# A change to a kernel

A Trainium2 kernel in raw Bass. Each change is traced through the code before it is run; then its result is given, and at the end why.

## The inputs

From the reference program:

~~~python
D_MODEL = 1024
BATCH = 1
SEQ = 256
DEPTH = 2
DIFF_HEADS = 4
DIFF_HEAD_DIM = 64
DIFF_V_DIM = 2 * DIFF_HEAD_DIM
DIFF_WIDTH = DIFF_HEADS * DIFF_V_DIM
WIN_HEADS = 8
WIN_KV_HEADS = 2
WIN_GROUP = WIN_HEADS // WIN_KV_HEADS
WIN_HEAD_DIM = 64
WIN_WIDTH = WIN_HEADS * WIN_HEAD_DIM
WINDOW = 128
BLOCK = 128
REL_BUCKETS = 32
REL_MAX_DIST = 128
TOTAL_HEADS = DIFF_HEADS + WIN_HEADS
C_DQ = DIFF_HEADS * 2 * DIFF_HEAD_DIM
C_DK = DIFF_HEADS * 2 * DIFF_HEAD_DIM
C_DV = DIFF_WIDTH
C_WQ = WIN_WIDTH
C_WK = WIN_KV_HEADS * WIN_HEAD_DIM
C_WV = WIN_KV_HEADS * WIN_HEAD_DIM
C_GATE = 2 * D_MODEL
IN_COLS = C_DQ + C_DK + C_DV + C_WQ + C_WK + C_WV + C_GATE
IN_SPLITS = (C_DQ, C_DQ + C_DK, C_DQ + C_DK + C_DV, C_DQ + C_DK + C_DV + C_WQ,
             C_DQ + C_DK + C_DV + C_WQ + C_WK, C_DQ + C_DK + C_DV + C_WQ + C_WK + C_WV)
N_GROUPS = 4
EXPERTS_PER_GROUP = 8
N_EXPERTS = N_GROUPS * EXPERTS_PER_GROUP
TOP_K = 2
EXPERT_HIDDEN = 512
MOE_BLOCK = 128
RMS_EPS = 1e-6
def setup_inputs(seed: int = 0) -> dict:
    key = jax.random.key(seed)
    ks = jax.random.split(key, 20)
    def nrm(k, shape, s):
        return jax.random.normal(k, shape, jnp.float32) * s
    L, D, F, E = DEPTH, D_MODEL, EXPERT_HIDDEN, N_EXPERTS
    return {
        'x': nrm(ks[0], (BATCH, SEQ, D), 1.0),
        'w_in': nrm(ks[1], (L, D, IN_COLS), D ** -0.5),
        'diff_lambda': nrm(ks[2], (L, 4, DIFF_HEAD_DIM), 0.1),
        'diff_subln': 1.0 + nrm(ks[3], (L, DIFF_V_DIM), 0.02),
        'win_sink': nrm(ks[4], (L, WIN_HEADS), 0.5),
        'w_branch_diff': nrm(ks[5], (L, DIFF_WIDTH, D), DIFF_WIDTH ** -0.5),
        'w_branch_win': nrm(ks[6], (L, WIN_WIDTH, D), WIN_WIDTH ** -0.5),
        'w_out': nrm(ks[7], (L, D, D), D ** -0.5),
        'rel_bias': nrm(ks[8], (REL_BUCKETS, TOTAL_HEADS), 0.5),
        'norm_mix': 1.0 + nrm(ks[9], (L, D), 0.02),
        'norm_ffn': 1.0 + nrm(ks[10], (L, D), 0.02),
        'w_router_group': nrm(ks[11], (L, D, N_GROUPS), D ** -0.5),
        'b_router_group': nrm(ks[12], (L, N_GROUPS), 0.01),
        'w_router_expert': nrm(ks[13], (L, D, E), D ** -0.5),
        'b_router_expert': nrm(ks[14], (L, E), 0.01),
        'w_exp_gate': nrm(ks[15], (L, E, D, F), D ** -0.5),
        'w_exp_up': nrm(ks[16], (L, E, D, F), D ** -0.5),
        'w_exp_down': nrm(ks[17], (L, E, F, D), F ** -0.5),
        'norm_final': 1.0 + nrm(ks[18], (D,), 0.02),
    }
def setup_inputs(seed=0):
    import zlib
    import numpy as np
    out = dict(_drawn_inputs(seed))
    spreads = {}
    factors = {'win_sink': 8.0, 'b_router_group': 2.926, 'norm_final': 8.506, 'b_router_expert': 3.342}
    for name, (base, spread) in spreads.items():
        noise = np.random.default_rng([zlib.crc32(name.encode()), seed]).standard_normal(out[name].shape)
        drawn = base * np.exp(spread * noise) if base else spread * noise
        out[name] = __import__('jax').numpy.asarray(drawn.astype(out[name].dtype))
    for name, factor in factors.items():
        out[name] = (out[name] * factor).astype(out[name].dtype)
    return out
~~~

## The kernel

This version passes the check below. Parts that the changes do not touch are left out, as marked.

~~~python
import math
from contextlib import ExitStack
import concourse.bass as bass
import numpy as np
from concourse import mybir
F32 = mybir.dt.float32
I32 = mybir.dt.int32
U32 = mybir.dt.uint32
ALU = mybir.AluOpType
ACT = mybir.ActivationFunctionType
AX = mybir.AxisListType
P = 128
DEPTH, S, D = 2, 256, 1024
TT = S // P
KD = D // P
DH, WH, KVH, HD = 4, 8, 2, 64
DW = DH * 2 * HD
WINDOW, BUCKETS = 128, 32
HEADS = DH + WH
GROUPS, PER_GROUP = 4, 8
E = GROUPS * PER_GROUP
F = 512
KF = F // P
SCALE = HD ** -0.5
EPS = 1e-6
NEG = -1e30
C_DQ, C_DK, C_DV, C_WQ = 0, DW, 2 * DW, 3 * DW
C_WKV = 4 * DW
C_GATE = C_WKV + 2 * KVH * HD
IN_COLS = C_GATE + 2 * D
REL = 2 * S - 1
SPAN = 3 * P
RING = 6
UNITS_MIX = 12
QUAD = 4
QUADS = E // QUAD
UNITS_QUAD = 3 * QUAD
UNITS_LAYER = UNITS_MIX + QUADS * UNITS_QUAD
TURNS_MIX = UNITS_MIX // RING
TURNS_QUAD = UNITS_QUAD // RING
TURNS_LAYER = UNITS_LAYER // RING
SLOTS = 32
ROUNDS = S // SLOTS
ITEMS = DH + WH // 2
GATE_TILES = 2 * KD
RG = 8
RW = RG + E
X_LOADED = 3
QKV_OUT = 17
QKV_ACT = (QKV_OUT + 1) // 2
QKV_DVE = QKV_OUT // 2
ADDS_MIX = 2 * TT
ADDS_LAYER = ADDS_MIX + QUADS * 2 * TT
DVE_STEPS_MIX = 54
DVE_STEPS_QUAD = 1
T_ID, T_TRI, T_ONES, T_IOTA = 0, P, 2 * P, 3 * P
T_GROUP = T_IOTA + S
T_LI = T_GROUP + E
T_OMLI = T_LI + DEPTH
T_W = T_OMLI + DEPTH
def lambda_init(layer):
    return 0.8 - 0.6 * math.exp(-0.3 * layer)
# ... lines 63 to 89 left out
def build(nc, A, out):
    ds = bass.ds
    with ExitStack() as ctx:
        def sb(name, shape, dt=F32):
            return ctx.enter_context(nc.sbuf_tensor(name, shape, dt))
        def pb(name, shape):
            return ctx.enter_context(nc.psum_tensor(name, shape, F32))
        def sem(name):
            return ctx.enter_context(nc.semaphore(name))
        ring = sb("ring", [P, RING, 8, 512])
        wkv = sb("wkv", [P, KD, 2 * KVH * HD])
        tab = sb("tab", [P, T_W])
        bias_t = sb("bias_t", [P, HEADS, SPAN])
        gain_mix = sb("gain_mix", [P, D])
        gain_ffn = sb("gain_ffn", [P, D])
        sub_g = sb("sub_g", [P, DEPTH])
        sinks = sb("sinks", [P, DEPTH, WH])
# ... lines 107 to 109 left out
        b_r = sb("b_r", [P, DEPTH, RW])
        relx = sb("relx", [BUCKETS + 1, HEADS])
        eps_c = sb("eps_c", [P, 1])
        x = sb("x", [P, TT, D])
        h = sb("h", [P, TT, D])
        hT = sb("hT", [P, KD, S])
        ss = sb("ss", [P, TT])
        rs = sb("rs", [P, TT])
# ... lines 118 to 142 left out
        cnt = sb("cnt", [1, E], I32)
        def view(name, tensor, start, shape, rows=P):
            pattern = "p " + " ".join("abcd"[:len(tensor.shape) - 1]) + " -> p (" + " ".join("abcd"[:len(tensor.shape) - 1]) + ")"
            flat = tensor[...].rearrange(pattern) if len(tensor.shape) > 2 else tensor[...]
            flat = flat[0:rows, start:start + math.prod(shape)]
            if len(shape) == 1:
                return flat
            names = "abcd"[:len(shape)]
            return flat.rearrange("p (" + " ".join(names) + ") -> p " + " ".join(names),
                                  **dict(zip(names, shape)))
        p_s = view("p_s", h, 0, (2, 2, TT, S))
        osq = view("osq", wkv, 0, (DH, S))
        aT = view("aT", wkv, DH * S, (2, TT, S))
        mtmp = view("mtmp", wkv, DH * S, (2, 2, S))
        mT = gates[:, 0, :, :]
        junk = odT[:, :, :].rearrange("p a b -> p (a b)")
        lamp = view("lamp", owT, 0, (DEPTH, 4, HD))
# ... lines 160 to 180 left out
        psS = pb("psS", [P, 2, 512])
        psT = pb("psT", [P, 2, 512])
        psO = pb("psO", [P, 2, 512])
        scratch = nc.dram_tensor("bias_scratch", (HEADS, 2 * S), F32)
        bias_src_in = sem("bias_src_in")
        tab_in = sem("tab_in")
        const_in = sem("const_in")
        x_in = sem("x_in")
        slot_in = [sem(f"slot_in{i}") for i in range(RING)]
        experts_free = sem("experts_free")
        wkv_in = sem("wkv_in")
        wkv_free = sem("wkv_free")
        gain_mix_in = sem("gain_mix_in")
        gain_ffn_in = sem("gain_ffn_in")
        gain_free = sem("gain_free")
# ... lines 196 to 202 left out
        eps_ready = sem("eps_ready")
        x_added = sem("x_added")
        squared = sem("squared")
        root_ready = sem("root_ready")
        h_ready = sem("h_ready")
# ... lines 208 to 219 left out
        aT_psum = sem("aT_psum")
        aT_ready = sem("aT_ready")
# ... lines 222 to 230 left out
        wout_done = sem("wout_done")
# ... lines 232 to 240 left out
        dve_step = sem("dve_step")
# ... lines 242 to 259 left out
        sp_marks = sem("sp_marks")
        pe_marks = sem("pe_marks")
        act_marks = sem("act_marks")
        dve_marks = sem("dve_marks")
        y_ready = sem("y_ready")
        y_out = sem("y_out")
        def kn(s):
            return ring[:, s, :, :]
        def kw(s):
            return ring[:, s, :, :].rearrange("p k n -> p (k n)").rearrange("p (k n) -> p k n", k=KF)
        BIAS_SRC, CONSTS = 3, 4
        block = ctx.enter_context(nc.Block())
        @block.sync
        def _(sp):
            sp.dma_start(x[:, :, :], A["x"].rearrange("b (t p) d -> p (b t) d", p=P)).then_inc(x_in, 16)
            MIX_PROJ = QKV_OUT + GATE_TILES
            proj_last = [4, 8, 13, QKV_OUT] + [QKV_OUT + 4 * (i + 1) for i in range(4)]
            with sp.Fori(0, DEPTH) as l:
                def expert(index, odd, i):
                    name = ("w_exp_gate", "w_exp_up", "w_exp_down")[i]
                    s = 3 * odd + i
                    order = "o (k p) n -> p (o k) n" if i == 2 else "o (p k) n -> p (o k) n"
                    return sp.dma_start(kw(s) if i == 2 else kn(s), A[name].rearrange("l e a b -> (l e) a b")[
                        ds(index, 1), :, :].rearrange(order, p=P)).then_inc(slot_in[s], 16)
                sp.wait_ge(gain_free, l * 2 + 1)
                sp.dma_start(gain_mix[:, :], A["norm_mix"][ds(l, 1), :].broadcast_to((P, D))).then_inc(gain_mix_in, 16)
                sp.dma_start(gain_ffn[:, :], A["norm_ffn"][ds(l, 1), :].broadcast_to((P, D))).then_inc(gain_ffn_in, 16)
                cols = [C_DQ, C_DK, C_DV, C_WQ] + [C_GATE + 512 * i for i in range(4)]
                for u, c in enumerate(cols):
                    if u < RING:
                        sp.wait_ge(experts_free, l * E + (u // 3 + 1))
                        sp.sem_inc(sp_marks, 1)
                    else:
                        sp.wait_ge(proj_done, l * MIX_PROJ + proj_last[u - RING])
                    sp.dma_start(kn(u % RING), A["w_in"][ds(l, 1), :, c:c + 512].rearrange(
                        "o (k p) n -> p (o k) n", p=P)).then_inc(slot_in[u % RING], 16)
                    if u == 1:
                        sp.wait_ge(wkv_free, l + 1)
                        sp.dma_start(wkv[:, :, :], A["w_in"][ds(l, 1), :, C_WKV:C_GATE].rearrange(
                            "o (k p) n -> p (o k) n", p=P)).then_inc(wkv_in, 16)
                for u, name in ((8, "w_branch_diff"), (9, "w_branch_win")):
                    sp.wait_ge(proj_done, l * MIX_PROJ + proj_last[u - RING])
                    sp.dma_start(kw(u % RING), A[name][ds(l, 1), :, :].rearrange(
                        "o (k p) n -> p (o k) n", p=P)).then_inc(slot_in[u % RING], 16)
                for u, c in ((10, 0), (11, 512)):
                    sp.wait_ge(proj_done, l * MIX_PROJ + proj_last[u - RING])
                    sp.dma_start(kn(u % RING), A["w_out"][ds(l, 1), :, c:c + 512].rearrange(
                        "o (k p) n -> p (o k) n", p=P)).then_inc(slot_in[u % RING], 16)
                sp.wait_ge(proj_done, l * MIX_PROJ + proj_last[6])
                expert(l * E, 0, 0)
                sp.wait_ge(proj_done, l * MIX_PROJ + proj_last[7])
                expert(l * E, 0, 1)
                sp.wait_ge(branch_done, l * KD + KD)
                expert(l * E, 0, 2)
                expert(l * E + 1, 1, 0)
                sp.wait_ge(wout_done, l * 2 * TT + 2 * TT - 1)
                expert(l * E + 1, 1, 1)
                sp.wait_ge(wout_done, l * 2 * TT + 2 * TT)
                expert(l * E + 1, 1, 2)
                with sp.Fori(0, E // 2 - 1) as pair:
                    for odd in range(2):
                        index = sp.snap(l * E + pair * 2 + (2 + odd))
                        sp.wait_ge(experts_free, l * E + pair * 2 + (2 + odd + 1))
                        sp.sem_inc(sp_marks, 1)
                        for i in range(3):
                            expert(index, odd, i)
            sp.wait_ge(gain_free, DEPTH * 2 + 1)
            sp.dma_start(gain_mix[:, :], A["norm_final"].unsqueeze(0).broadcast_to((P, D))).then_inc(gain_mix_in, 16)
            out_v = out.rearrange("b (t p) d -> p (b t) d", p=P)
            for t in range(TT):
                sp.wait_ge(y_ready, t + 1)
                sp.dma_start(out_v[:, t, :], h[:, t, :]).then_inc(y_out, 16)
            sp.wait_ge(y_out, TT * 16)
        @block.gpsimd
        def _(pool):
            pool.memset(eps_c[:, :], EPS).then_inc(eps_ready, 1)
            pool.memset(w_r[:, :, :, GROUPS:RG], 0.0).then_inc(router_pad, 1)
            pool.memset(b_r[:, :, GROUPS:RG], NEG).then_inc(router_pad, 1)
            pool.wait_ge(bias_row_sb, 1)
            pool.dma_start(scratch.ap()[:, 0:REL], f_sb).then_inc(bias_out, 16)
            pool.wait_ge(bias_out, 16)
            pool.dma_start(bias_t[:, :, :], bass.AP(scratch, 0, [[1, P], [2 * S, HEADS], [1, SPAN]])).then_inc(bias_in, 16)
            for l in range(DEPTH):
                pool.dma_start(w_r[:, l, :, 0:GROUPS],
                               A["w_router_group"][l].rearrange("(p k) n -> p k n", p=P)).then_inc(router_in, 16)
                pool.dma_start(w_r[:, l, :, RG:RW],
                               A["w_router_expert"][l].rearrange("(p k) n -> p k n", p=P)).then_inc(router_in, 16)
            pool.dma_start(b_r[:, :, 0:GROUPS],
                           A["b_router_group"].unsqueeze(0).broadcast_to((P, DEPTH, GROUPS))).then_inc(router_in, 16)
        @block.tensor
        def _(pe):
# ... lines 351 to 353 left out
            def transposes(l, norm, t):
                pe.wait_ge(h_ready, l * (2 * TT) + (norm * TT + t + 1))
                dst = psT if t == 0 else psO
                for b in range(2):
                    for k in range(4):
                        i = pe.transpose(dst[:, b, k * P:(k + 1) * P], h[:, t, (4 * b + k) * P:(4 * b + k + 1) * P], ident)
                    i.then_inc(hT_psum, 1)
            def hT_copied(l, norm, t):
                pe.wait_ge(hT_act, l * (2 * TT) + (norm * TT + t + 1))
                pe.wait_ge(hT_dve, l * (2 * TT) + (norm * TT + t + 1))
            def proj_bank_free(l, n):
                m = n - 2
                if m < 0:
                    return
                if m < QKV_OUT and m % 2:
                    pe.wait_ge(proj_dve, l * QKV_DVE + (m // 2 + 1))
                else:
                    done = m // 2 + 1 if m < QKV_OUT else QKV_ACT + m - QKV_OUT + 1
                    pe.wait_ge(proj_act, l * (QKV_ACT + GATE_TILES) + done)
            def slot_loaded(l, u):
                pe.wait_ge(slot_in[u % RING], l * (16 * TURNS_LAYER) + 16 * (u // RING + 1))
            def feature_tile(l, n, w):
                proj_bank_free(l, n)
                for k in range(KD):
                    i = pe.matmul(psA[:, n % 2, 0:S], w[:, k, :], hT[:, k, :], start=(k == 0), stop=(k == KD - 1))
                return i.then_inc(proj_done, 1)
            def token_tile(l, n, t, w, width):
                proj_bank_free(l, n)
                for k in range(KD):
                    i = pe.matmul(psA[:, n % 2, 0:width], hT[:, k, t * P:(t + 1) * P], w[:, k, :],
                                  start=(k == 0), stop=(k == KD - 1))
                return i.then_inc(proj_done, 1)
            def scores(l, i):
                if i:
                    pe.wait_ge(scores_read, l * ITEMS + i)
                for t in range(TT):
                    for c in range(2):
                        r = slice(HD * c, HD * c + HD)
                        if i < DH:
                            qm, km = qkT[r, i, :], qkT[r, DH + i, :]
                        else:
                            j = i - DH
                            qm, km = qkT[r, 8 + j, :], kdup[r, 2 * j // (WH // KVH), :]
                        m = pe.matmul(psS[:, c, t * S:(t + 1) * S], qm[:, t * P:(t + 1) * P], km, start=True, stop=True)
                m.then_inc(scores_done, 1)
            def attend(l, i):
                pe.wait_ge(a_ready, l * ITEMS + (i + 1))
                if i:
                    pe.wait_ge(aT_ready, l * ITEMS + i)
                comps = 1 if i < DH else 2
                for c in range(comps):
                    for kt in range(TT):
                        for qt in range(TT):
                            m = pe.transpose(psT[:, c, kt * S + qt * P:kt * S + (qt + 1) * P],
                                             p_s[:, i % 2, c, qt, kt * P:(kt + 1) * P], ident)
                m.then_inc(aT_psum, 1)
                pe.wait_ge(aT_ready, l * ITEMS + (i + 1))
                if i:
                    pe.wait_ge(o_ready, l * ITEMS + i)
                for kt in range(TT):
                    for c in range(comps):
                        if i < DH:
                            o, v = psO[:, 0, 0:S], dv[:, kt, i * P:(i + 1) * P]
                        else:
                            kv = 2 * (i - DH) // (WH // KVH)
                            o, v = psO[HD * c:HD * c + HD, 0, 0:S], wv[:, kt, kv * HD:(kv + 1) * HD]
                        m = pe.matmul(o, v, aT[:, c, kt, :], start=(kt == 0), stop=(kt == TT - 1))
                m.then_inc(av_done, 1)
            def sum_squares(l, pair):
                pe.wait_ge(o_squared, l * DH + 2 * pair + 2)
                if pair:
                    pe.wait_ge(oss_root, l * 2 + 1)
                pe.matmul(psO[:, 1, :], ones, osq[:, 2 * pair:2 * pair + 2, :].rearrange("p a b -> p (a b)"),
                          start=True, stop=True).then_inc(oss_done, 1)
            def expert_up(x_cols, s):
                for k in range(KD):
                    for g in range(4):
                        m = pe.matmul(psT[SLOTS * g:SLOTS * (g + 1), 0, 0:2 * P], x_cols(k),
                                      ring[:, s:s + 2, k, g * P:(g + 1) * P], start=(k == 0), stop=(k == KD - 1))
                return m
            def expert_down(s):
                for j in range(KF):
                    for g in range(4):
                        m = pe.matmul(psT[SLOTS * g:SLOTS * (g + 1), 1, 0:S], hidT[:, SLOTS * j:SLOTS * (j + 1)],
                                      kw(s)[:, j, g * S:(g + 1) * S], start=(j == 0), stop=(j == KF - 1))
                return m
            over = pe.alloc_register("over_rounds_pe")
            pe.reg_mov(over, 0)
            with pe.Fori(0, DEPTH) as l:
# ... lines 443 to 469 left out
                for i in range(ITEMS):
                    u = 4 + i // 2
                    if i % 2 == 0:
                        slot_loaded(l, u)
                    for c in range(2):
                        col = (2 * i + c) % 4 * P
                        m = feature_tile(l, n, kn(u % RING)[:, :, col:col + P])
                        n += 1
                    if i + 1 < ITEMS:
                        scores(l, i + 1)
                    attend(l, i)
                    if i in (2, 4):
                        sum_squares(l, i // 2 - 1)
# ... lines 483 to 495 left out
                def wout(t, half):
                    slot_loaded(l, 10 + half)
                    if t:
                        pe.wait_ge(x_added, l * ADDS_LAYER + (X_LOADED + half + 1))
                    for k in range(KD):
                        m = pe.matmul(psS[:, half, :], mT[:, k, t * P:(t + 1) * P], kn((10 + half) % RING)[:, k, :],
                                      start=(k == 0), stop=(k == KD - 1))
                    m.then_inc(wout_done, 1)
                def router(t):
                    hT_copied(l, 1, t)
                    for k in range(KD):
                        m = pe.matmul(psA[:, t, 0:RW], hT[:, k, t * P:(t + 1) * P],
                                      w_r[:, ds(l, 1), k, :].rearrange("p o n -> p (o n)"), start=(k == 0), stop=(k == KD - 1))
                    m.then_inc(logits_done, 1)
# ... lines 510 to 528 left out
                with pe.Fori(0, QUADS) as q:
# ... lines 530 to 542 left out
                    for j in range(QUAD):
# ... lines 544 to 550 left out
                        expert_up(lambda k: xg[:, k, SLOTS * j:SLOTS * (j + 1)], s).then_inc(gu_done, 1)
                        pe.wait_ge(hid_ready, lq * QUAD + (j + 1))
                        pe.transpose(psO[:, 0, 0:P], hid[:, :], ident).then_inc(hidT_psum, 1)
                        pe.wait_ge(hidT_ready, lq * QUAD + (j + 1))
                        pe.wait_ge(slot_in[s + 2], l * (16 * TURNS_LAYER) + q * (16 * TURNS_QUAD) + loaded)
                        expert_down(s + 2).then_inc(down_done, 1)
                        count = pe.value_load(cnt[0:1, ds(q * QUAD + j, 1)], min_val=0, max_val=S)
                        with pe.If(count > SLOTS):
                            pe.wait_ge(ys_dve, lq * QUAD + (j + 1))
                            pe.wait_ge(ys_act, lq * QUAD + (j + 1))
# ... lines 561 to 587 left out
                                    pe.nop()
                                with pe.Else():
                                    pe.nop()
                            pe.nop()
                        with pe.Else():
                            pe.nop()
                        pe.wait_ge(down_done, lq * QUAD + (j + 1))
                        pe.sem_inc(experts_free, 1)
                    pe.wait_ge(wT_ready, lq + 1)
                    pe.wait_ge(ys_dve, lq * QUAD + QUAD)
                    pe.wait_ge(ys_act, lq * QUAD + QUAD)
                    for t in range(TT):
                        for half in range(2):
                            if t:
                                pe.wait_ge(x_added, l * ADDS_LAYER + q * (2 * TT) + (ADDS_MIX + X_LOADED + 1 + half))
                            pe.matmul(psA[:, half, :], wT[:, t * P:(t + 1) * P], ys[:, half * 512:(half + 1) * 512],
                                      start=True, stop=True).then_inc(comb_done, 1)
        @block.scalar
        def _(act):
            def square_rows(l, norm, added):
                for t in range(TT):
                    act.wait_ge(x_added, added + 2 * t)
                    act.activation(junk, x[:, t, :], ACT.Square, accum_out=ss[:, t:t + 1]).then_inc(squared, 1)
                    act.wait_ge(squared, l * (2 * TT) + (norm * TT + t + 1))
                    act.activation(rs[:, t:t + 1], ss[:, t:t + 1], ACT.Sqrt, bias=eps_c[:, :], scale=1.0 / D).then_inc(root_ready, 1)
            def copy_hT(l, norm, t):
                act.wait_ge(hT_psum, l * 8 + (norm * 4 + 2 * t + 1))
                src = psT if t == 0 else psO
                act.activation(hT[:, 0:4, t * P:(t + 1) * P], src[:, 0, :].rearrange("p (k s) -> p k s", k=4),
                               ACT.Copy).then_inc(hT_act, 1)
# ... lines 618 to 628 left out
                        m = act.activation(sinkexp[:, b, 2 * c:2 * c + 2], nmx[:, b, 2 * c:2 * c + 2], ACT.Exp,
                                           bias=sinks[:, ds(l, 1), hd + c])
                m.then_inc(p_ready, 1)
            act.dma_start(hot, A["hot"]).then_inc(bias_src_in, 16)
            act.dma_start(relx[0:BUCKETS, :], A["rel_bias"]).then_inc(bias_src_in, 16)
            act.dma_start(relx[BUCKETS:BUCKETS + 1, :], A["window_row"]).then_inc(bias_src_in, 16)
            act.dma_start(tab[:, :], A["tables"]).then_inc(tab_in, 16)
            act.dma_start(lamp[:, :, :, :],
                          A["diff_lambda"].unsqueeze(0).broadcast_to((P, DEPTH, 4, HD))).then_inc(const_in, 16)
            act.dma_start(sub_g[:, :], A["diff_subln"].rearrange("l p -> p l"), allow_slow_non_contiguous=True).then_inc(const_in, 16)
            act.dma_start(sinks[:, :, :], A["win_sink"].unsqueeze(0).broadcast_to((P, DEPTH, WH))).then_inc(const_in, 16)
            act.dma_start(b_r[:, :, RG:RW],
                          A["b_router_expert"].unsqueeze(0).broadcast_to((P, DEPTH, E))).then_inc(const_in, 16)
            act.wait_ge(x_in, 16)
            act.sem_inc(x_added, X_LOADED)
            act.wait_ge(lam_sums, 1)
            act.activation(lam2[:, :, :], lam2[:, :, :], ACT.Exp).then_inc(lam_exp, 1)
            act.wait_ge(eps_ready, 1)
            over = act.alloc_register("over_rounds_act")
            act.reg_mov(over, 0)
            with act.Fori(0, DEPTH) as l:
                square_rows(l, 0, l * ADDS_LAYER + (X_LOADED - 2))
                for t in range(TT):
                    copy_hT(l, 0, t)
                outs = ([qkT[:, i, :] for i in range(8)] + [None] + [wv[:, t, :] for t in range(TT)]
# ... lines 654 to 664 left out
                for i in range(ITEMS):
                    exps(l, i)
                    for c in range(2):
                        n = QKV_OUT + 2 * i + c
                        g = 2 * i + c
                        act.wait_ge(proj_done, l * (QKV_OUT + GATE_TILES) + (n + 1))
                        act.activation(gates[:, g // KD, g % KD, :], psA[:, n % 2, 0:S], ACT.Tanh, scale=0.5).then_inc(proj_act, 1)
                    comps = 1 if i < DH else 2
                    act.wait_ge(aT_psum, l * ITEMS + (i + 1))
                    act.activation(aT[:, 0:comps, :, :].rearrange("p c t s -> p c (t s)"), psT[:, 0:comps, :],
                                   ACT.Copy).then_inc(aT_ready, 1)
                    if i < DH:
                        act.wait_ge(o_ready, l * ITEMS + (i + 1))
                        act.activation(osq[:, i, :], odT[:, i, :], ACT.Square).then_inc(o_squared, 1)
                    if i in (2, 4):
                        pair = i // 2 - 1
                        act.wait_ge(oss_done, l * 2 + (pair + 1))
                        act.activation(osq[:, 2 * pair:2 * pair + 2, :].rearrange("p a b -> p (a b)"), psO[:, 1, :], ACT.Sqrt,
                                       bias=eps_c[:, :], scale=1.0 / (2 * HD)).then_inc(oss_root, 1)
                square_rows(l, 1, l * ADDS_LAYER + (X_LOADED + 2))
                for t in range(TT):
                    copy_hT(l, 1, t)
                for t in range(TT):
# ... lines 688 to 730 left out
                            act.nop()
                        with act.Else():
                            act.nop()
            square_rows(DEPTH, 0, DEPTH * ADDS_LAYER + (X_LOADED - 2))
        @block.vector
        def _(dve):
            class Steps:
                def __init__(self, semaphore, base):
                    self.semaphore, self.base, self.n = semaphore, base, 0
                def then(self, ins):
                    self.n += 1
                    ins.then_inc(self.semaphore, 1)
                    dve.wait_ge(self.semaphore, self.base + self.n)
                def then_alone(self, ins):
                    self.then(ins)
                    dve.sem_inc(dve_marks, 1)
            pre = Steps(pre_step, 0)
            dve.wait_ge(bias_row, 1)
            dve.tensor_copy(f_sb, psA[0:HEADS, 0, 0:REL]).then_inc(bias_row_sb, 1)
            dve.wait_ge(tab_in, 16)
# ... lines 751 to 753 left out
                    pre.then(dve.tensor_tensor(lamp[:, l, 2 * i, :], lamp[:, l, 2 * i, :], lamp[:, l, 2 * i + 1, :], ALU.mult))
                    m = dve.tensor_reduce(lam2[:, l, i:i + 1], lamp[:, l, 2 * i, :], AX.X, ALU.add)
            m.then_inc(lam_sums, 1)
            dve.wait_ge(lam_exp, 1)
            pre.then(dve.tensor_tensor(neg_lam[:, :], lam2[:, :, 1], lam2[:, :, 0], ALU.subtract))
            pre.then(dve.tensor_tensor(neg_lam[:, :], neg_lam[:, :], tab[:, T_LI:T_LI + DEPTH], ALU.subtract))
            pre.then(dve.tensor_tensor(sub_g[:, :], sub_g[:, :], tab[:, T_OMLI:T_OMLI + DEPTH], ALU.mult))
            dve.sem_inc(experts_free, 2)
            dve.sem_inc(wkv_free, 1)
            dve.sem_inc(gain_free, 1)
            def norm_rows(l, gain, st):
                for t in range(TT):
                    dve.wait_ge(root_ready, l * (2 * TT) + (t + 1))
                    st.then(dve.reciprocal(rs[:, t:t + 1], rs[:, t:t + 1]))
                    yield dve.scalar_tensor_tensor(h[:, t, :], x[:, t, :], rs[:, t:t + 1], gain[:, :], ALU.mult, ALU.mult)
            def copy_hT(l, norm, t):
                dve.wait_ge(hT_psum, l * 8 + (norm * 4 + 2 * t + 2))
                src = psT if t == 0 else psO
                dve.tensor_copy(hT[:, 4:8, t * P:(t + 1) * P],
                                src[:, 1, :].rearrange("p (k s) -> p k s", k=4)).then_inc(hT_dve, 1)
            def backwards(head, heads, t):
                last = SPAN - 1 - (1 - t) * P
                step = SPAN if heads > 1 else 0
                return bass.AP(bias_t, head * SPAN + last, [[HEADS * SPAN, P], [step, 2], [-1, S]])
# ... lines 778 to 813 left out
            dve.reg_mov(over, 0)
            with dve.Fori(0, DEPTH) as l:
                st = Steps(dve_step, dve.snap(l * DVE_STEPS_MIX))
                dve.wait_ge(gain_mix_in, l * 16 + 16)
                for m in norm_rows(l, gain_mix, st):
                    m.then_inc(h_ready, 1)
                for t in range(TT):
                    copy_hT(l, 0, t)
                outs = ([qkT[:, i, :] for i in range(8)] + [None] + [wv[:, t, :] for t in range(TT)]
# ... lines 823 to 929 left out
                with dve.Fori(0, QUADS) as q:
# ... lines 931 to 979 left out
                    for t in range(TT):
                        for half in range(2):
                            dve.wait_ge(comb_done, lq * (2 * TT) + (2 * t + half + 1))
                            c = slice(half * 512, half * 512 + 512)
                            dve.tensor_tensor(x[:, t, c], x[:, t, c], psA[:, half, :], ALU.add).then_inc(x_added, 1)
                    dve.wait_ge(x_added, l * ADDS_LAYER + q * (2 * TT) + (ADDS_MIX + 2 * TT + X_LOADED))
                    dve.sem_inc(dve_marks, 1)
            dve.wait_ge(gain_mix_in, DEPTH * 16 + 16)
            for m in norm_rows(DEPTH, gain_mix, Steps(dve_step, DEPTH * DVE_STEPS_MIX)):
                m.then_inc(y_ready, 1)
_INS = ["x", "w_in", "diff_lambda", "diff_subln", "win_sink", "w_branch_diff", "w_branch_win", "w_out", "rel_bias",
        "norm_mix", "norm_ffn", "w_router_group", "b_router_group", "w_router_expert", "b_router_expert",
        "w_exp_gate", "w_exp_up", "w_exp_down", "norm_final"]
def kernel(**inputs):
# ... lines 994 to 997 left out
    tables, hot, window_row = shape_tables()
    for name, a in [(n, inputs[n]) for n in _INS] + [("tables", tables), ("hot", hot), ("window_row", window_row)]:
        a = np.ascontiguousarray(a)
        arrays[f"in_{name}_dram"] = a
        aps[name] = nc.dram_tensor(f"in_{name}_dram", a.shape, mybir.dt.from_np(a.dtype), kind="ExternalInput").ap()
    out = nc.dram_tensor("out_0_dram", (1, S, D), F32, kind="ExternalOutput").ap()
# ... lines 1004 to 1007 left out
~~~

## The check

Each version is built for the chip and then run in the instruction-level simulator with its race detector on. The run must end, and the outputs must be finite and agree with the reference within bounds. A version can fail by a data race, a semaphore race, a deadlock, NaN or inf, wrong values, a read of memory that it has not written, or a refusal by the build. The simulator fills memory that was never written with NaN and refuses most reads of bytes that still belong to an earlier tile.

## Change 1, to the kernel above

~~~diff
--- before.py
+++ after.py
@@ -51,7 +51,7 @@
 QKV_DVE = QKV_OUT // 2
 ADDS_MIX = 2 * TT
 ADDS_LAYER = ADDS_MIX + QUADS * 2 * TT
-DVE_STEPS_MIX = 54
+DVE_STEPS_MIX = 52
 DVE_STEPS_QUAD = 1
 T_ID, T_TRI, T_ONES, T_IOTA = 0, P, 2 * P, 3 * P
 T_GROUP = T_IOTA + S
@@ -110,6 +110,7 @@
         b_r = sb("b_r", [P, DEPTH, RW])
         relx = sb("relx", [BUCKETS + 1, HEADS])
         eps_c = sb("eps_c", [P, 1])
+        warm = sb("warm", [P, 1])
         x = sb("x", [P, TT, D])
         h = sb("h", [P, TT, D])
         hT = sb("hT", [P, KD, S])
@@ -185,9 +186,11 @@
         bias_src_in = sem("bias_src_in")
         tab_in = sem("tab_in")
         const_in = sem("const_in")
-        x_in = sem("x_in")
+        x_in = [sem(f"x_in{t}") for t in range(TT)]
         slot_in = [sem(f"slot_in{i}") for i in range(RING)]
-        experts_free = sem("experts_free")
+        gu_free = sem("gu_free")
+        down_free = sem("down_free")
+        norm_step = sem("norm_step")
         wkv_in = sem("wkv_in")
         wkv_free = sem("wkv_free")
         gain_mix_in = sem("gain_mix_in")
@@ -261,7 +264,6 @@
         pe_marks = sem("pe_marks")
         act_marks = sem("act_marks")
         dve_marks = sem("dve_marks")
-        y_ready = sem("y_ready")
         y_out = sem("y_out")
         def kn(s):
             return ring[:, s, :, :]
@@ -271,7 +273,8 @@
         block = ctx.enter_context(nc.Block())
         @block.sync
         def _(sp):
-            sp.dma_start(x[:, :, :], A["x"].rearrange("b (t p) d -> p (b t) d", p=P)).then_inc(x_in, 16)
+            for t in range(TT):
+                sp.dma_start(x[:, t, :], A["x"].rearrange("b (t p) d -> p (b t) d", p=P)[:, t, :]).then_inc(x_in[t], 16)
             MIX_PROJ = QKV_OUT + GATE_TILES
             proj_last = [4, 8, 13, QKV_OUT] + [QKV_OUT + 4 * (i + 1) for i in range(4)]
             with sp.Fori(0, DEPTH) as l:
@@ -283,11 +286,10 @@
                         ds(index, 1), :, :].rearrange(order, p=P)).then_inc(slot_in[s], 16)
                 sp.wait_ge(gain_free, l * 2 + 1)
                 sp.dma_start(gain_mix[:, :], A["norm_mix"][ds(l, 1), :].broadcast_to((P, D))).then_inc(gain_mix_in, 16)
-                sp.dma_start(gain_ffn[:, :], A["norm_ffn"][ds(l, 1), :].broadcast_to((P, D))).then_inc(gain_ffn_in, 16)
                 cols = [C_DQ, C_DK, C_DV, C_WQ] + [C_GATE + 512 * i for i in range(4)]
                 for u, c in enumerate(cols):
                     if u < RING:
-                        sp.wait_ge(experts_free, l * E + (u // 3 + 1))
+                        sp.wait_ge(down_free if u % 3 == 2 else gu_free, l * E + (u // 3 + 1))
                         sp.sem_inc(sp_marks, 1)
                     else:
                         sp.wait_ge(proj_done, l * MIX_PROJ + proj_last[u - RING])
@@ -297,6 +299,8 @@
                         sp.wait_ge(wkv_free, l + 1)
                         sp.dma_start(wkv[:, :, :], A["w_in"][ds(l, 1), :, C_WKV:C_GATE].rearrange(
                             "o (k p) n -> p (o k) n", p=P)).then_inc(wkv_in, 16)
+                    if u == 3:
+                        sp.dma_start(gain_ffn[:, :], A["norm_ffn"][ds(l, 1), :].broadcast_to((P, D))).then_inc(gain_ffn_in, 16)
                 for u, name in ((8, "w_branch_diff"), (9, "w_branch_win")):
                     sp.wait_ge(proj_done, l * MIX_PROJ + proj_last[u - RING])
                     sp.dma_start(kw(u % RING), A[name][ds(l, 1), :, :].rearrange(
@@ -319,15 +323,18 @@
                 with sp.Fori(0, E // 2 - 1) as pair:
                     for odd in range(2):
                         index = sp.snap(l * E + pair * 2 + (2 + odd))
-                        sp.wait_ge(experts_free, l * E + pair * 2 + (2 + odd + 1))
+                        sp.wait_ge(gu_free, l * E + pair * 2 + (2 + odd + 1))
                         sp.sem_inc(sp_marks, 1)
-                        for i in range(3):
-                            expert(index, odd, i)
+                        expert(index, odd, 0)
+                        expert(index, odd, 1)
+                        sp.wait_ge(down_free, l * E + pair * 2 + (2 + odd + 1))
+                        sp.sem_inc(sp_marks, 1)
+                        expert(index, odd, 2)
             sp.wait_ge(gain_free, DEPTH * 2 + 1)
             sp.dma_start(gain_mix[:, :], A["norm_final"].unsqueeze(0).broadcast_to((P, D))).then_inc(gain_mix_in, 16)
             out_v = out.rearrange("b (t p) d -> p (b t) d", p=P)
             for t in range(TT):
-                sp.wait_ge(y_ready, t + 1)
+                sp.wait_ge(h_ready, DEPTH * (2 * TT) + t + 1)
                 sp.dma_start(out_v[:, t, :], h[:, t, :]).then_inc(y_out, 16)
             sp.wait_ge(y_out, TT * 16)
         @block.gpsimd
@@ -335,6 +342,12 @@
             pool.memset(eps_c[:, :], EPS).then_inc(eps_ready, 1)
             pool.memset(w_r[:, :, :, GROUPS:RG], 0.0).then_inc(router_pad, 1)
             pool.memset(b_r[:, :, GROUPS:RG], NEG).then_inc(router_pad, 1)
+            pool.dma_start(lamp[:, :, :, :],
+                           A["diff_lambda"].unsqueeze(0).broadcast_to((P, DEPTH, 4, HD))).then_inc(const_in, 16)
+            pool.dma_start(sub_g[:, :], A["diff_subln"].rearrange("l p -> p l"), allow_slow_non_contiguous=True).then_inc(const_in, 16)
+            pool.dma_start(sinks[:, :, :], A["win_sink"].unsqueeze(0).broadcast_to((P, DEPTH, WH))).then_inc(const_in, 16)
+            pool.dma_start(b_r[:, :, RG:RW],
+                           A["b_router_expert"].unsqueeze(0).broadcast_to((P, DEPTH, E))).then_inc(const_in, 16)
             pool.wait_ge(bias_row_sb, 1)
             pool.dma_start(scratch.ap()[:, 0:REL], f_sb).then_inc(bias_out, 16)
             pool.wait_ge(bias_out, 16)
@@ -396,7 +409,7 @@
                             qm, km = qkT[r, 8 + j, :], kdup[r, 2 * j // (WH // KVH), :]
                         m = pe.matmul(psS[:, c, t * S:(t + 1) * S], qm[:, t * P:(t + 1) * P], km, start=True, stop=True)
                 m.then_inc(scores_done, 1)
-            def attend(l, i):
+            def turn_weights(l, i):
                 pe.wait_ge(a_ready, l * ITEMS + (i + 1))
                 if i:
                     pe.wait_ge(aT_ready, l * ITEMS + i)
@@ -407,6 +420,8 @@
                             m = pe.transpose(psT[:, c, kt * S + qt * P:kt * S + (qt + 1) * P],
                                              p_s[:, i % 2, c, qt, kt * P:(kt + 1) * P], ident)
                 m.then_inc(aT_psum, 1)
+            def attend(l, i):
+                comps = 1 if i < DH else 2
                 pe.wait_ge(aT_ready, l * ITEMS + (i + 1))
                 if i:
                     pe.wait_ge(o_ready, l * ITEMS + i)
@@ -473,10 +488,12 @@
                         slot_loaded(l, u)
                     for c in range(2):
                         col = (2 * i + c) % 4 * P
-                        m = feature_tile(l, n, kn(u % RING)[:, :, col:col + P])
+                        feature_tile(l, n, kn(u % RING)[:, :, col:col + P])
                         n += 1
-                    if i + 1 < ITEMS:
-                        scores(l, i + 1)
+                        if c == 0:
+                            if i + 1 < ITEMS:
+                                scores(l, i + 1)
+                            turn_weights(l, i)
                     attend(l, i)
                     if i in (2, 4):
                         sum_squares(l, i // 2 - 1)
@@ -551,10 +568,14 @@
                         expert_up(lambda k: xg[:, k, SLOTS * j:SLOTS * (j + 1)], s).then_inc(gu_done, 1)
                         pe.wait_ge(hid_ready, lq * QUAD + (j + 1))
                         pe.transpose(psO[:, 0, 0:P], hid[:, :], ident).then_inc(hidT_psum, 1)
+                        count = pe.value_load(cnt[0:1, ds(q * QUAD + j, 1)], min_val=0, max_val=S)
+                        with pe.If(count <= SLOTS):
+                            pe.sem_inc(gu_free, 1)
+                        with pe.Else():
+                            pe.nop()
                         pe.wait_ge(hidT_ready, lq * QUAD + (j + 1))
                         pe.wait_ge(slot_in[s + 2], l * (16 * TURNS_LAYER) + q * (16 * TURNS_QUAD) + loaded)
                         expert_down(s + 2).then_inc(down_done, 1)
-                        count = pe.value_load(cnt[0:1, ds(q * QUAD + j, 1)], min_val=0, max_val=S)
                         with pe.If(count > SLOTS):
                             pe.wait_ge(ys_dve, lq * QUAD + (j + 1))
                             pe.wait_ge(ys_act, lq * QUAD + (j + 1))
@@ -588,11 +609,11 @@
                                     pe.nop()
                                 with pe.Else():
                                     pe.nop()
-                            pe.nop()
+                            pe.sem_inc(gu_free, 1)
                         with pe.Else():
                             pe.nop()
                         pe.wait_ge(down_done, lq * QUAD + (j + 1))
-                        pe.sem_inc(experts_free, 1)
+                        pe.sem_inc(down_free, 1)
                     pe.wait_ge(wT_ready, lq + 1)
                     pe.wait_ge(ys_dve, lq * QUAD + QUAD)
                     pe.wait_ge(ys_act, lq * QUAD + QUAD)
@@ -604,12 +625,11 @@
                                       start=True, stop=True).then_inc(comb_done, 1)
         @block.scalar
         def _(act):
-            def square_rows(l, norm, added):
-                for t in range(TT):
-                    act.wait_ge(x_added, added + 2 * t)
-                    act.activation(junk, x[:, t, :], ACT.Square, accum_out=ss[:, t:t + 1]).then_inc(squared, 1)
-                    act.wait_ge(squared, l * (2 * TT) + (norm * TT + t + 1))
-                    act.activation(rs[:, t:t + 1], ss[:, t:t + 1], ACT.Sqrt, bias=eps_c[:, :], scale=1.0 / D).then_inc(root_ready, 1)
+            def square_row(l, norm, t, added):
+                act.wait_ge(x_added, added + 2 * t)
+                act.activation(junk, x[:, t, :], ACT.Square, accum_out=ss[:, t:t + 1]).then_inc(squared, 1)
+                act.wait_ge(squared, l * (2 * TT) + (norm * TT + t + 1))
+                act.activation(rs[:, t:t + 1], ss[:, t:t + 1], ACT.Sqrt, bias=eps_c[:, :], scale=1.0 / D).then_inc(root_ready, 1)
             def copy_hT(l, norm, t):
                 act.wait_ge(hT_psum, l * 8 + (norm * 4 + 2 * t + 1))
                 src = psT if t == 0 else psO
@@ -629,25 +649,20 @@
                         m = act.activation(sinkexp[:, b, 2 * c:2 * c + 2], nmx[:, b, 2 * c:2 * c + 2], ACT.Exp,
                                            bias=sinks[:, ds(l, 1), hd + c])
                 m.then_inc(p_ready, 1)
+            act.dma_start(tab[:, :], A["tables"]).then_inc(tab_in, 16)
             act.dma_start(hot, A["hot"]).then_inc(bias_src_in, 16)
             act.dma_start(relx[0:BUCKETS, :], A["rel_bias"]).then_inc(bias_src_in, 16)
             act.dma_start(relx[BUCKETS:BUCKETS + 1, :], A["window_row"]).then_inc(bias_src_in, 16)
-            act.dma_start(tab[:, :], A["tables"]).then_inc(tab_in, 16)
-            act.dma_start(lamp[:, :, :, :],
-                          A["diff_lambda"].unsqueeze(0).broadcast_to((P, DEPTH, 4, HD))).then_inc(const_in, 16)
-            act.dma_start(sub_g[:, :], A["diff_subln"].rearrange("l p -> p l"), allow_slow_non_contiguous=True).then_inc(const_in, 16)
-            act.dma_start(sinks[:, :, :], A["win_sink"].unsqueeze(0).broadcast_to((P, DEPTH, WH))).then_inc(const_in, 16)
-            act.dma_start(b_r[:, :, RG:RW],
-                          A["b_router_expert"].unsqueeze(0).broadcast_to((P, DEPTH, E))).then_inc(const_in, 16)
-            act.wait_ge(x_in, 16)
-            act.sem_inc(x_added, X_LOADED)
+            act.wait_ge(eps_ready, 1)
+            for t in range(TT):
+                act.wait_ge(x_in[t], 16)
+                act.sem_inc(x_added, 1 + t * (X_LOADED - 1))
+                square_row(0, 0, t, X_LOADED - 2)
             act.wait_ge(lam_sums, 1)
             act.activation(lam2[:, :, :], lam2[:, :, :], ACT.Exp).then_inc(lam_exp, 1)
-            act.wait_ge(eps_ready, 1)
             over = act.alloc_register("over_rounds_act")
             act.reg_mov(over, 0)
             with act.Fori(0, DEPTH) as l:
-                square_rows(l, 0, l * ADDS_LAYER + (X_LOADED - 2))
                 for t in range(TT):
                     copy_hT(l, 0, t)
                 outs = ([qkT[:, i, :] for i in range(8)] + [None] + [wv[:, t, :] for t in range(TT)]
@@ -669,10 +684,11 @@
                         g = 2 * i + c
                         act.wait_ge(proj_done, l * (QKV_OUT + GATE_TILES) + (n + 1))
                         act.activation(gates[:, g // KD, g % KD, :], psA[:, n % 2, 0:S], ACT.Tanh, scale=0.5).then_inc(proj_act, 1)
-                    comps = 1 if i < DH else 2
-                    act.wait_ge(aT_psum, l * ITEMS + (i + 1))
-                    act.activation(aT[:, 0:comps, :, :].rearrange("p c t s -> p c (t s)"), psT[:, 0:comps, :],
-                                   ACT.Copy).then_inc(aT_ready, 1)
+                        if c == 0:
+                            comps = 1 if i < DH else 2
+                            act.wait_ge(aT_psum, l * ITEMS + (i + 1))
+                            act.activation(aT[:, 0:comps, :, :].rearrange("p c t s -> p c (t s)"), psT[:, 0:comps, :],
+                                           ACT.Copy).then_inc(aT_ready, 1)
                     if i < DH:
                         act.wait_ge(o_ready, l * ITEMS + (i + 1))
                         act.activation(osq[:, i, :], odT[:, i, :], ACT.Square).then_inc(o_squared, 1)
@@ -681,7 +697,8 @@
                         act.wait_ge(oss_done, l * 2 + (pair + 1))
                         act.activation(osq[:, 2 * pair:2 * pair + 2, :].rearrange("p a b -> p (a b)"), psO[:, 1, :], ACT.Sqrt,
                                        bias=eps_c[:, :], scale=1.0 / (2 * HD)).then_inc(oss_root, 1)
-                square_rows(l, 1, l * ADDS_LAYER + (X_LOADED + 2))
+                for t in range(TT):
+                    square_row(l, 1, t, l * ADDS_LAYER + (X_LOADED + 2))
                 for t in range(TT):
                     copy_hT(l, 1, t)
                 for t in range(TT):
@@ -731,7 +748,10 @@
                             act.nop()
                         with act.Else():
                             act.nop()
-            square_rows(DEPTH, 0, DEPTH * ADDS_LAYER + (X_LOADED - 2))
+                act.activation(warm[:, :], eps_c[:, :], ACT.Sqrt)
+                nl = act.snap(l + 1)
+                for t in range(TT):
+                    square_row(nl, 0, t, nl * ADDS_LAYER + (X_LOADED - 2))
         @block.vector
         def _(dve):
             class Steps:
@@ -744,6 +764,18 @@
                 def then_alone(self, ins):
                     self.then(ins)
                     dve.sem_inc(dve_marks, 1)
+            def norm_rows(l):
+                dve.wait_ge(gain_mix_in, l * 16 + 16)
+                st = Steps(norm_step, l * TT)
+                for t in range(TT):
+                    dve.wait_ge(root_ready, l * (2 * TT) + (t + 1))
+                    st.then(dve.reciprocal(rs[:, t:t + 1], rs[:, t:t + 1]))
+                    dve.scalar_tensor_tensor(h[:, t, :], x[:, t, :], rs[:, t:t + 1], gain_mix[:, :], ALU.mult,
+                                             ALU.mult).then_inc(h_ready, 1)
+            dve.sem_inc(gain_free, 1)
+            dve.sem_inc(gu_free, 2)
+            dve.sem_inc(down_free, 2)
+            dve.sem_inc(wkv_free, 1)
             pre = Steps(pre_step, 0)
             dve.wait_ge(bias_row, 1)
             dve.tensor_copy(f_sb, psA[0:HEADS, 0, 0:REL]).then_inc(bias_row_sb, 1)
@@ -754,18 +786,11 @@
                     pre.then(dve.tensor_tensor(lamp[:, l, 2 * i, :], lamp[:, l, 2 * i, :], lamp[:, l, 2 * i + 1, :], ALU.mult))
                     m = dve.tensor_reduce(lam2[:, l, i:i + 1], lamp[:, l, 2 * i, :], AX.X, ALU.add)
             m.then_inc(lam_sums, 1)
+            norm_rows(0)
             dve.wait_ge(lam_exp, 1)
             pre.then(dve.tensor_tensor(neg_lam[:, :], lam2[:, :, 1], lam2[:, :, 0], ALU.subtract))
             pre.then(dve.tensor_tensor(neg_lam[:, :], neg_lam[:, :], tab[:, T_LI:T_LI + DEPTH], ALU.subtract))
             pre.then(dve.tensor_tensor(sub_g[:, :], sub_g[:, :], tab[:, T_OMLI:T_OMLI + DEPTH], ALU.mult))
-            dve.sem_inc(experts_free, 2)
-            dve.sem_inc(wkv_free, 1)
-            dve.sem_inc(gain_free, 1)
-            def norm_rows(l, gain, st):
-                for t in range(TT):
-                    dve.wait_ge(root_ready, l * (2 * TT) + (t + 1))
-                    st.then(dve.reciprocal(rs[:, t:t + 1], rs[:, t:t + 1]))
-                    yield dve.scalar_tensor_tensor(h[:, t, :], x[:, t, :], rs[:, t:t + 1], gain[:, :], ALU.mult, ALU.mult)
             def copy_hT(l, norm, t):
                 dve.wait_ge(hT_psum, l * 8 + (norm * 4 + 2 * t + 2))
                 src = psT if t == 0 else psO
@@ -814,9 +839,6 @@
             dve.reg_mov(over, 0)
             with dve.Fori(0, DEPTH) as l:
                 st = Steps(dve_step, dve.snap(l * DVE_STEPS_MIX))
-                dve.wait_ge(gain_mix_in, l * 16 + 16)
-                for m in norm_rows(l, gain_mix, st):
-                    m.then_inc(h_ready, 1)
                 for t in range(TT):
                     copy_hT(l, 0, t)
                 outs = ([qkT[:, i, :] for i in range(8)] + [None] + [wv[:, t, :] for t in range(TT)]
@@ -984,9 +1006,7 @@
                             dve.tensor_tensor(x[:, t, c], x[:, t, c], psA[:, half, :], ALU.add).then_inc(x_added, 1)
                     dve.wait_ge(x_added, l * ADDS_LAYER + q * (2 * TT) + (ADDS_MIX + 2 * TT + X_LOADED))
                     dve.sem_inc(dve_marks, 1)
-            dve.wait_ge(gain_mix_in, DEPTH * 16 + 16)
-            for m in norm_rows(DEPTH, gain_mix, Steps(dve_step, DEPTH * DVE_STEPS_MIX)):
-                m.then_inc(y_ready, 1)
+                norm_rows(dve.snap(l + 1))
 _INS = ["x", "w_in", "diff_lambda", "diff_subln", "win_sink", "w_branch_diff", "w_branch_win", "w_out", "rel_bias",
         "norm_mix", "norm_ffn", "w_router_group", "b_router_group", "w_router_expert", "b_router_expert",
         "w_exp_gate", "w_exp_up", "w_exp_down", "norm_final"]
~~~

### Trace

1. The diff, in order.
- `DVE_STEPS_MIX` goes from 54 to 52.
- New `warm` [P,1]; `x_in` is split in two; `experts_free` becomes `gu_free` and `down_free`; `norm_step` is added and `y_ready` removed.
- SP: x is loaded by row tile; `gain_ffn` moves to after unit 3; expert loads wait on the two new semaphores; the output waits on `h_ready`.
- Pool: takes the four `const_in` loads (`lamp`, `sub_g`, `sinks`, `b_r`).
- PE: `attend` is split into `turn_weights` and `attend`, the first placed between the two gate tiles; `value_load` of `cnt` moves earlier; `gu_free` and `down_free` are raised.
- ACT: `square_row` by tile; the first layer's pair runs before the loop, with `x_added` raised in two parts; the `aT` copy follows gate c=0; `warm` is written; the next layer's squares run at the loop end.
- DVE: `norm_rows` moves to before the loop and to the loop end; the initial free increments move to the front.

2. `DVE_STEPS_MIX`. The old `norm_rows` spent one `st.then` per tile, so two per layer on `dve_step`. They now go to `norm_step` with base `l * TT`: trips 0, 1 and 2 have bases 0, 2 and 4. 54 − 2 = 52. The count agrees.

3. Loads of x. Each tile has its own semaphore, and ACT waits `x_in[t]` at 16 before reading `x[:, t, :]`. The Trainium skill (DMA page) says only the full 16 means that the data has landed; each DMA having its own semaphore meets that. DVE reads x in `norm_rows(0)` after `root_ready`, which follows the square of that tile. Closed.

4. `x_added` at the start. Before: `act.sem_inc(x_added, X_LOADED)` raises it by 3. After: `act.sem_inc(x_added, 1 + t * (X_LOADED - 1))`. For t=0 that is 1. For t=1 it is 1 + 1·2 = 3. Is the total still 3? It is 1 + 3 = 4. The second argument is an increment, as the old single call with 3 shows, so the count now stands one above `X_LOADED` for the rest of the kernel. ACT's own two waits, 1 and 3, still pass.

5. Who relies on that base? In `wout` at t=1: `pe.wait_ge(x_added, l * ADDS_LAYER + (X_LOADED + half + 1))`. At l=0, half=0 it asks for 4, which was 3 from the load plus the first residual add. Now 4 is there before any add. At half=1 it asks for 5, which one add supplies instead of two.

6. What does that wait guard? `wout` writes `psS[:, half, :]` for t=0 and then for t=1: bank 0 is used by (0,0) and (1,0), bank 1 by (0,1) and (1,1). `ADDS_MIX = 2 * TT` is four adds per mix phase, in DVE lines left out, each consuming one `wout` result. Printed lines give no other wait in `wout` at t=1: `slot_loaded(l, 10 + half)` was already met by t=0. So PE can start the t=1, half=0 group, with `start=True`, while DVE still has to read bank 0 for t=0. The PSUM page of the skill says two engines in one bank × quadrant at once collide, and TensorE issue order does not hold back a VectorE read. Here is an unordered write and read of one bank.

7. The same shift elsewhere. `square_row(l, 1, t, l * ADDS_LAYER + (X_LOADED + 2))` at l=0, t=0 asks for 5: formerly 3 + 2 adds, both halves of row tile 0. Now 4 + 1, so ACT may read `x[:, 0, :]` of 1024 columns while DVE is writing columns 512 to 1023. At t=1 it asks for 7, met after three adds, not four. In the combine, PE at t=1, q=0, half=0 asks for `ADDS_MIX + X_LOADED + 1` = 8: base 4 plus four mix adds gives 8 with no combine add done, so `psA[:, 0, :]` may be overwritten before it is read. DVE's own closing wait asks for 4 + 4 + 3 = 11 at q=0, met after seven of eight adds. Every later wait on `x_added` is met one count early.

8. Could the semaphore itself race? ACT's increments precede every DVE add through the chain `root_ready`, `h_ready` and the projections. The value 4 is therefore always reached by ACT alone; the wait is deterministic and simply too early. The memory accesses are what lack an order.

9. Expert frees. Up-slots are released after `hid_ready` for `count <= SLOTS`; `hid_ready` comes after `gu_done` through the hidden expert lines. Otherwise the release comes at the end of the overflow branch. One raise each way per expert, so 32 per layer plus DVE's 2: the waits `l * E + 1` and `l * E + 2` at u<6 hold. `down_free` follows `down_done`. The availability of `cnt` at the earlier `value_load`, and the inside of the overflow rounds, are left out.

10. Reordered attention. ACT does `exps(i)`, tanh c=0, the `aT` copy, tanh c=1; PE does tile c=0, scores(i+1), `turn_weights(i)`, tile c=1, `attend(i)`. At i=0, `a_ready` needs exps(0) only, and tile c=1 needs a bank freed by earlier tiles. `scores(i+1)` waits for `scores_read` of item i. No cycle at i=0, a middle item or i=7. The `aT` overwrite waits `aT_psum`, whose transposes complete after the earlier `attend` matmuls because the skill's TensorE page has matmuls complete in program order.

11. `h_ready`: two per norm, four per layer; the final `norm_rows` gives 9 and 10, which matches SP's `DEPTH * (2 * TT) + t + 1`. `const_in` keeps four DMAs, and Pool may issue DMAs to SBUF. `warm` is written from `eps_c` after `eps_ready` and never read. Where `hot` and `f_sb` live is left out, so whether the earlier free increments expose them stays open.

12. Weighing: the overcount of `x_added` is certain on every run, and its first use is `wout` at t=1, half=0, where `psS` bank 0 loses its only printed guard against DVE's read. The ACT read of x and the combine on `psA` follow. The forecast is a data race; wrong sums would be only its consequence.

Verdict before the run: it fails with a data race (chance of passing: 4 in 100).

### Result

The version failed with a data race.

~~~text
PsumBankConflict: PSUM bank conflict (core 0): DVE READ(psS) and the earlier PE WRITE(psS) both use PSUM bank 2, partitions 0-31, and nothing orders them: the earlier instruction is PE instruction #469 and engine DVE is only synchronized with PE instructions through #459.
Prior Instruction I-949 :  PE Matmult out=[dt.float32@psS_set:[[1024, 128], [1, 512]]] in=[dt.float32@ring_set+16896:[[24576, 128], [1, 512]], dt.float32@gates_set+384:[[4096, 128], [1, 128]]] start_tensor_calc=False stop_tensor_calc=False tile_size=(128, 128) tile_position=(0, 0) 
Current Instruction I-2980 : DVE TensorScalarPtr wait:S[wout_done]>=R[DVE_tmp_2977] out=[dt.float32@x_set:[[2048, 128], [1, 512]]] in=[dt.float32@psS_set:[[1024, 128], [1, 512]], 0.5, dt.float32@x_set:[[2048, 128], [1, 512]]] op0=AluOpType.mult reverse0=False op1=AluOpType.add reverse1=False apply_transpose=False is_tensor_scalar_addr=False is_scalar_tensor_tensor=True is_tensor_tensor_scan=False negate_second_output=False  update:S[x_added]++1
Prior Instruction Traceback:
  File 
~~~

## Trying a fix

Steps 4 to 6 found this. The write, PE #469, has `ring_set+16896` and `gates_set+384`: slot 4, k=1, t=1, half=0. DVE still reads `psS` half 0, PSUM bank 2; `x_added` must start at 3, which also corrects the places in step 7.

~~~diff
--- before.py
+++ after.py
@@ -657,5 +657,5 @@
             for t in range(TT):
                 act.wait_ge(x_in[t], 16)
-                act.sem_inc(x_added, 1 + t * (X_LOADED - 1))
+                act.sem_inc(x_added, 1 + t * (X_LOADED - 2))
                 square_row(0, 0, t, X_LOADED - 2)
             act.wait_ge(lam_sums, 1)
~~~

The increments become 1 and 2, total 3, so ACT's waits at 1 and 3 hold and every later wait on `x_added` regains its old meaning, `psS`, `psA` and `x` alike. No space or instruction is added. The main risk is a fault hidden until now in the expert loop: the earlier read of `cnt`, the split frees, or the norm at the loop's end, where left-out lines matter. Chance of passing: 80 in 100.

The patched version passed the check.

The pass confirms that a start count of 3 closes the reported pair and leaves no later fault that the check finds; the patched version was not run on a chip. The patch cures the fault by restoring a total, adds no wait, and gives up neither the split load of x nor the early squares. Raising `X_LOADED` to 4 instead would break the increments and ACT's own waits, so the increment is the place to mend.

## Why change 1 failed

The deciding rule is in the message: one PSUM bank, shared partitions, no order. Before the change a count of 4 on `x_added` meant the load's 3 and the first mix add, so PE could not start the t=1 group before DVE had read the t=0 result.

A run on a chip could go wrong (not run): the PSUM page says such an overlap raises `PSUM_COLLISION` and spoils reads, and a late DVE read would find the t=1 group's data.

The trace in hindsight. Step 4 decided it with its sum, and step 6 named the reported pair; both hold.

Step 6 had no printed DVE mix adds to rest on, since those lines are left out; the message's second instruction, which waits on `wout_done` and raises `x_added`, shows that read. The further early waits of step 7 were never reported singly, but all rest on the same base, so they are gone from the patched version. Its pass also settles, for the simulator and the inputs of this check, the doubts about `cnt` and the early free increments, which steps 9 and 11 left open for want of printed lines. It agrees with step 10, which found no fault in the attention order.

To carry over. When one semaphore increment is split over a loop, add up the increments over all trips and compare the total with the constant that later waits add to; passing the first waits proves nothing, because an overcount of one opens each later wait that counts from that total one event early, whether it guards the reuse of a buffer or the arrival of data.
